# A change to a kernel

A Trainium2 kernel in Tile. Each change is traced through the code before it is run; then its result is given, and at the end why.

## The inputs

From the reference program:

~~~python
D_MODEL = 1024
BATCH = 1
SEQ = 512
DEPTH = 1
N_MEM = 256
RMS_EPS = 1e-6
GN_EPS = 1e-5
ATT_HEADS = 8
ATT_HEAD_DIM = 64
ATT_WIDTH = ATT_HEADS * ATT_HEAD_DIM
ROT_DIM = ATT_HEAD_DIM // 4
ROPE_THETA = 500000.0
DILATED_PATTERNS = ((128, 1), (512, 4), (2048, 16))
RET_HEADS = 4
RET_HEAD_DIM = 128
RET_WIDTH = RET_HEADS * RET_HEAD_DIM
RET_CHUNK = 128
RET_ROPE_THETA = 10000.0
MIX_WIDTH = ATT_WIDTH + RET_WIDTH
IN_PROJ_WIDTH = 3 * ATT_WIDTH + 4 * RET_WIDTH
XATT_HEADS = 4
XATT_HEAD_DIM = D_MODEL // XATT_HEADS
FFN_HIDDEN = -(-(8 * D_MODEL) // (3 * 256)) * 256
GRID_W = 64
CTX_LEN = 256
EPS = 1e-6
N_MOD = 6
GDN_HEADS = 8
GDN_DK = 128
GDN_DV = 128
GDN_CONV = 5
GDN_CHUNK = 64
DT_MIN = 0.001
DT_MAX = 0.1
GDN_QKV_W = GDN_HEADS * (2 * GDN_DK + GDN_DV)
MLA_HEADS = 8
MLA_Q_LORA = 384
MLA_KV_LORA = 256
MLA_NOPE = 128
MLA_ROPE = 64
MLA_V = 128
MLA_QK = MLA_NOPE + MLA_ROPE
Q_BLOCK = 128
ROPE_THETA_2 = 10000.0
ROPE_AXIS = MLA_ROPE // 2
D_FF = 4 * D_MODEL
def setup_inputs(seed=0):
    out = dict(first_inputs(seed))
    for name, value in second_inputs(seed + 1).items():
        if name != "x":
            out[name + "_2"] = value
    return out
def setup_inputs(seed=0):
    import zlib
    import numpy as np
    out = dict(_drawn_inputs(seed))
    spreads = {}
    factors = {'ret_gn_g': 2.725,
     'ctx_2': 5.697,
     'b_mod_2': 7.742,
     'norm_attn_2': 8.0,
     'norm_mlp_2': 8.0,
     'gdn_out_norm_2': 8.0,
     'mla_q_a_norm_2': 8.0,
     'mla_kv_a_norm_2': 8.0,
     'w_uq_2': 2.993,
     'q_norm_2': 8.0,
     'k_norm_2': 8.0}
    for name, (base, spread) in spreads.items():
        noise = np.random.default_rng([zlib.crc32(name.encode()), seed]).standard_normal(out[name].shape)
        drawn = base * np.exp(spread * noise) if base else spread * noise
        out[name] = jnp.asarray(drawn.astype(out[name].dtype))
    for name, factor in factors.items():
        out[name] = (out[name] * factor).astype(out[name].dtype)
    return out
~~~

## The kernel

This version passes the check below. Parts that the changes do not touch are left out, as marked.

~~~python
import math
from contextlib import ExitStack
import numpy as np
import concourse.bass as bass
import concourse.tile as tile
from concourse import mybir
F32 = mybir.dt.float32
F32R = mybir.dt.float32r
BF = mybir.dt.bfloat16
AF = mybir.ActivationFunctionType
OP = mybir.AluOpType
AX = mybir.AxisListType
PSUM = bass.MemoryType.PSUM
P = 128
D = 1024
T = 512
NEG = -1.0e30
PHASE_A = dict(a=((4, 18), (2, 14)))
PHASE_B = dict(a=((3, 15), (2, 8)), w=((3, 4), (2, 7), (1.5, 4), (1, 3)))
PHASE_C = dict(a=((6, 6), (4, 4), (3, 3), (2, 3)), t=((3, 3), (2, 8)))
PHASE_D = dict(a=((4, 21), (2, 20)))
BANKS_A = dict(pt=2, sc=3, fl=1)
BANKS_B = dict(pt=2, sc=4)
BANKS_C = dict(pt=1, sc=3, pa=2)
# ... lines 25 to 28 left out
    def tab(rot, theta):
        inv = np.float32(theta) ** (-(np.arange(0, rot, 2, dtype=np.float32) / np.float32(rot)))
        ang = (pos[:, None] * inv[None, :].astype(np.float32)).astype(np.float64)
        return np.cos(ang).astype(np.float32), np.sin(ang).astype(np.float32)
    def tok(a):
        return np.ascontiguousarray(a.reshape(4, 128, -1).transpose(1, 0, 2))
# ... lines 35 to 63 left out
class Kernel:
    def __init__(self, ctx, tc, ap):
        self.ctx, self.tc, self.nc, self.ap = ctx, tc, tc.nc, ap
        e = ctx.enter_context
        self.const = e(tc.tile_pool(name="const", bufs=1))
        self.wp = e(tc.tile_pool(name="wp", bufs=2))
        self.xt = e(tc.tile_pool(name="xt", bufs=1))
        self.tmp = e(tc.tile_pool(name="tmp", bufs=2))
        self.fill_stack = ExitStack()
        self.fill = self.fill_stack.enter_context(tc.tile_pool(name="fill", bufs=1, side="right"))
        self.xs_stack = ExitStack()
        self.xs = self.xs_stack.enter_context(tc.tile_pool(name="xs", bufs=1))
        self.dram = e(tc.tile_pool(name="dram", bufs=1, space=bass.MemoryType.DRAM))
        self.pg = e(tc.tile_pool(name="pgp", bufs=2, space=PSUM))
# ... lines 78 to 80 left out
        self.mhalf = self.const.tile([128, 8], F32, name="mhalf")
        self.nc.gpsimd.memset(self.mhalf, -0.5)
    def psum(self, **banks):
        if getattr(self, "ps", None) is not None:
            self.ps_stack.close()
        self.ps_stack = ExitStack()
        self.ps = self.ps_stack.enter_context(self.tc.tile_pool(name="ps", bufs=1, space=PSUM, reuse_waits="tile"))
        self.banks = banks
    def bank(self, shape, tag):
        if tag == "pg":
            return self.pg.tile(shape, F32, name=tag)
        return self.ps.tile(shape, F32, name=tag, bufs=self.banks[tag])
    def phase(self, **sizes):
        if getattr(self, "pages", None) is not None:
            self.phase_stack.close()
        self.phase_stack = ExitStack()
        self.pages = None
        if sizes:
            self.pages = self.phase_stack.enter_context(self.tc.tile_pool(name="pages", bufs=1, reuse_waits="tile"))
        self.sizes = {k: sorted(v) for k, v in sizes.items()}
    def page(self, shape, dtype=F32, s="a"):
        n = 4 * math.prod(shape)
        for kib, bufs in self.sizes[s]:
            if n <= kib * 1024:
                tag = f"{s}{int(kib * 1024)}"
                return self.pages.tile([128] + list(shape), dtype, name=tag, tag=tag, bufs=bufs)
        raise ValueError(n)
    def load_const(self, name, shape, page=False):
        t = self.page(shape[1:]) if page else self.const.tile(shape, F32, name=name)
        self.nc.sync.dma_start(t, self.ap[name])
        return t
    def brow(self, src, n=D):
        t = self.page([n])
        a = bass.AP(tensor=src.tensor, offset=src.offset, ap=[[0, 128], [1, n]])
        self.nc.sync.dma_start(t, a)
        return t
    def split(self, hi, lo, src, scale=None):
        nc = self.nc
        if scale is None:
            nc.scalar.activation(hi, src, AF.Copy)
            nc.vector.tensor_tensor(lo, src, hi.bitcast(F32), op=OP.subtract)
        else:
            nc.scalar.activation(hi, src, AF.Copy, scale=scale)
            nc.vector.scalar_tensor_tensor(lo, src, scale, hi.bitcast(F32), op0=OP.mult, op1=OP.subtract)
    def weights(self, w, k0, kt, f0, fn, again=0):
# ... lines 126 to 128 left out
        for g in range(0, kt, kg):
            n = min(kg, kt - g)
            r0 = (k0 + g) * 128
            raw = self.wp.tile([128, n, fn], F32, name="wraw", bufs=2)
# ... lines 133 to 136 left out
            hi = self.wp.tile([128, n, fn], F32R, name="whi", bufs=2)
            lo = self.wp.tile([128, n, fn], F32R, name="wlo", bufs=2)
# ... lines 139 to 142 left out
    def mm3(self, out, a, b, start, stop):
        mm = self.nc.tensor.matmul
        mm(out, a[0], b[0], start=start, stop=False)
        mm(out, a[0], b[1], start=False, stop=False)
        mm(out, a[1], b[0], start=False, stop=stop)
    def rstd(self, ss, n, eps, tag="rstd"):
        g = self.nc.gpsimd
        w = ss.shape[1]
        t = self.tmp.tile([128, w], F32, name=tag + "m")
        g.tensor_scalar(t, ss, 1.0 / n, eps, op0=OP.mult, op1=OP.add)
        r = self.tmp.tile([128, w], F32, name=tag)
        g.tensor_tensor(r, t, self.mhalf[:, :w], op=OP.pow)
        return r
    def sumsq(self, src, tag="ss"):
        junk = self.tmp.tile([128, D], BF, name="junk", bufs=1)[:, :src.shape[-1]]
        ss = self.tmp.tile([128, 1], F32, name=tag)
        self.nc.scalar.activation(junk, src, AF.Square, accum_out=ss)
        return ss
    def xT_tiles(self, nk=8, n=T):
        hi = self.xt.tile([128, nk, n], F32R, name="xhi")
        lo = self.xt.tile([128, nk, n], F32R, name="xlo")
        return hi, lo
    def norm_T(self, xt, t, XT, gB):
        nc = self.nc
        r = self.rstd(self.sumsq(xt), D, 1e-6)
        xn = self.page([D])
        nc.vector.scalar_tensor_tensor(xn, xt, r, gB, op0=OP.mult, op1=OP.mult)
        for g in range(2):
            pt = self.bank([128, 4, 128], "pt")
            for k in range(4):
                nc.tensor.transpose(pt[:, k], xn[:, (4 * g + k) * 128:(4 * g + k + 1) * 128], self.ident)
            s = (slice(None), slice(4 * g, 4 * g + 4), slice(t * 128, t * 128 + 128))
            self.split(XT[0][s], XT[1][s], pt)
    def pre(self, g):
        gB = self.brow(g)
        XT = self.xT_tiles()
        for t in range(4):
            self.norm_T(self.x[t], t, XT, gB)
        return self.by_k(XT)
    def proj_tok(self, X, w, f0, nt=4, fn=256, W=None):
        kt = len(X)
        W = W or self.weights(w, 0, kt, f0, fn)
        for t2 in range(nt // 2):
            ps = self.bank([128, 2, fn], "pg")
            for i in range(2):
                t = 2 * t2 + i
                for k in range(kt):
                    a = [v[:, t * 128:t * 128 + 128] for v in X[k]]
                    self.mm3(ps[:, i], a, W[k], k == 0, k == kt - 1)
            yield t2, ps
    def proj_feat(self, X, w, f0, nf=2, n=T):
        kt = len(X)
        W = self.weights(w, 0, kt, f0, nf * 128)
        for f in range(nf):
            ps = self.bank([128, n], "pg")
            for k in range(kt):
                a = [v[:, f * 128:f * 128 + 128] for v in W[k]]
                self.mm3(ps, a, X[k], k == 0, k == kt - 1)
            yield f, ps
    def out_proj(self, YT, w, k0, sink):
        kt = len(YT)
        for c in range(4):
            ps = [self.bank([128, 256], ("sc", "pg")[t % 2]) for t in range(4)]
            W = []
            for g in range(0, kt, 4):
# ... lines 208 to 214 left out
                W = []
            for t in range(4):
                sink(c, t, ps[t])
    def post(self, g, add=None):
# ... lines 219 to 221 left out
        ss = [self.tmp.tile([128, 4], F32, name=f"yss{t}", bufs=1) for t in range(4)]
        def take(c, t, p):
            cs = slice(c * 256, c * 256 + 256)
            junk = self.tmp.tile([128, 256], BF, name="yjunk", bufs=1)
            if add is None:
                nc.scalar.activation(junk, p, AF.Square, accum_out=ss[t][:, c:c + 1])
                nc.vector.tensor_tensor(y[t][:, cs], p, gB[:, cs], op=OP.mult)
            else:
                a = add[t][:, cs]
                nc.vector.tensor_tensor(a, p, a, op=OP.add)
                nc.scalar.activation(junk, a, AF.Square, accum_out=ss[t][:, c:c + 1])
                nc.gpsimd.tensor_tensor(a, a, gB[:, cs], op=OP.mult)
        def end():
            for t in range(4):
                s1 = self.tmp.tile([128, 1], F32, name="yss")
                nc.vector.tensor_reduce(s1, ss[t], AX.X, OP.add)
                r = self.rstd(s1, D, 1e-6)
                nc.vector.scalar_tensor_tensor(self.x[t], y[t], r, self.x[t], op0=OP.mult, op1=OP.add)
        return take, end
    @staticmethod
    def by_k(XT):
        return [[v[:, k] for v in XT] for k in range(8)]
    def rope(self, v, tab, hn, half):
        nc = self.nc
        n = 2 * half
        for t0 in (0, 2):
            a, b = self.page([2, hn, n]), self.page([2, hn, n])
            vt = v[:, t0:t0 + 2]
            def tb(i, j):
                return tab[:, t0:t0 + 2, None, i:j].to_broadcast([128, 2, hn, j - i])
            nc.vector.tensor_tensor(a, vt[..., :n], tb(0, n), op=OP.mult)
            nc.vector.tensor_tensor(b[..., :half], vt[..., half:n], tb(n, n + half), op=OP.mult)
            nc.vector.tensor_tensor(b[..., half:], vt[..., :half], tb(n + half, 2 * n), op=OP.mult)
            nc.vector.tensor_tensor(vt[..., :n], a, b, op=OP.add)
    def to_feat(self, v, c0):
        pt = self.bank([128, 4, 128], "pt")
        for t in range(4):
            self.nc.tensor.transpose(pt[:, t], v[:, t, c0:c0 + 128], self.ident)
        r = self.page([512], F32R), self.page([512], F32R)
        self.split(r[0], r[1], pt.rearrange("p a b -> p (a b)"))
        return r
    def mixer(self):
        nc, ap = self.nc, self.ap
        XT = self.pre(ap["pre_mix_g"])
# ... lines 266 to 269 left out
        cnt = self.load_const("cnt", [128, 512], True)
        def proj(f0, func=AF.Copy):
            t = self.page([4, 256])
            for t2, ps in self.proj_tok(XT, w, f0):
                nc.scalar.activation(t[:, 2 * t2:2 * t2 + 2], ps, func)
            return t
        rg = [proj(3072 + c * 256, AF.Silu) for c in range(2)]
        def dilated(q, k, v, h0):
            for h in range(4):
# ... lines 279 to 283 left out
                den = self.tmp.tile([128, 4], F32, name="aden")
                for i in range(4):
# ... lines 286 to 290 left out
                    mx = self.tmp.tile([128, 1], F32, name="amx")
                    nc.vector.tensor_tensor_reduce(pr[:, :n], sc[:, :n], cmask[:, c0:], 1.0, NEG, OP.add, OP.max, accum_out=mx)
                    nm = self.tmp.tile([128, 1], F32, name="anm")
# ... lines 294 to 303 left out
                rd = self.tmp.tile([128, 4], F32, name="ard")
                nc.vector.reciprocal(rd, den)
                sq = self.page([4, 64])
                ss = self.tmp.tile([128, 4], F32, name="ass")
# ... lines 308 to 315 left out
        def retention(q, k, v, c):
            for hh in range(2):
# ... lines 318 to 334 left out
                mv = self.tmp.tile([128, 4, 2], F32, name="rmv")
                for t in range(4):
                    bs = self.tmp.tile([128, 6], F32, name="rbs")
                    nc.vector.bn_stats(bs, po[:, t])
                    nc.vector.bn_aggr(mv[:, t], bs)
                va = self.tmp.tile([128, 4], F32, name="rva")
                nc.gpsimd.tensor_scalar(va, mv[:, :, 1], 1e-5, None, op0=OP.add)
                r = self.tmp.tile([128, 4], F32, name="rr")
# ... lines 343 to 359 left out
        YT = self.xT_tiles()
# ... lines 361 to 368 left out
    def memory(self):
        nc, ap = self.nc, self.ap
        gB = self.brow(ap["mem_norm_g"])
        MT = [self.page([4, 256], F32R) for _ in range(4)]
# ... lines 373 to 382 left out
        M = [[MT[k // 4 * 2 + i][:, k % 4] for i in range(2)] for k in range(8)]
        w = ap["w_kv_mem"][0]
        K, V = [], []
        for h in range(4):
            W = self.weights(w, 0, 8, h * 256, 256)
# ... lines 388 to 394 left out
        for h in range(4):
            W = self.weights(w, 0, 8, D + h * 256, 256)
# ... lines 397 to 404 left out
    def cross(self):
        nc, ap = self.nc, self.ap
        K, V = self.memory()
        XT = self.pre(ap["pre_mem_g"])
        OT = []
        def queries(h):
            q = [self.page([2, 512], F32R) for _ in range(2)]
            for f, ps in self.proj_feat(XT, ap["w_q_mem"][0], h * 256):
                self.split(q[0][:, f], q[1][:, f], ps)
            return q
        def attend(h, q):
            pT = [self.page([2, 512], F32R) for _ in range(2)]
            pts = [self.bank([128, 4, 128], "pt") for _ in range(2)]
            for t2 in range(2):
# ... lines 419 to 423 left out
                mx = self.tmp.tile([128, 2], F32, name="xmx")
                nc.vector.tensor_reduce(mx, sc, AX.X, OP.max)
                nm = self.tmp.tile([128, 2], F32, name="xnm")
                nc.vector.tensor_scalar(nm, mx, -1.0 / 16, None, op0=OP.mult)
                p = self.page([2, 256])
                l = self.tmp.tile([128, 2], F32, name="xl")
                for i in range(2):
                    nc.scalar.activation(p[:, i], sc[:, i], AF.Exp, bias=nm[:, i:i + 1], scale=1.0 / 16, accum_out=l[:, i:i + 1])
                rl = self.tmp.tile([128, 2], F32, name="xrl")
# ... lines 433 to 455 left out
    def swiglu(self):
        nc, ap = self.nc, self.ap
        XT = self.pre(ap["pre_ffn_g"])
        w, wd = ap["w_gate_up"][0], ap["w_down"][0]
        y = [self.page([D]) for _ in range(4)]
        def hidden(f0, nf):
            out, sg = [], []
            for f, ps in self.proj_feat(XT, w, f0 * 128, nf):
                g = self.page([512])
                nc.scalar.activation(g, ps, AF.Silu)
                sg.append(g)
            for f, ps in self.proj_feat(XT, w, 2816 + f0 * 128, nf):
                nc.vector.tensor_tensor(sg[f], sg[f], ps, op=OP.mult)
                h = self.page([2, 512], F32R)
                self.split(h[:, 0], h[:, 1], sg[f])
                out.append([h[:, 0], h[:, 1]])
            return out
        def keep(c, t, p):
            nc.scalar.activation(y[t][:, c * 256:c * 256 + 256], p, AF.Copy)
        H = []
# ... lines 476 to 479 left out
        H = []
# ... lines 481 to 485 left out
    def dbg(self, name, t):
        if name in self.ap:
            self.nc.sync.dma_start(self.ap[name], t)
    def rows_T(self, srcs, tag, func=None, eng=None, pool=None):
        nc = self.nc
        n = sum(k for _, k in srcs)
        r = (pool or self.tmp).tile([128, 128], F32, name="rows" + (tag if pool else "r"), bufs=1)[:n]
# ... lines 493 to 501 left out
    def cols(self, srcs, tag, pool=None, eng=None):
        pt = self.rows_T(srcs, tag, None, eng, pool)
        c = (pool or self.const).tile([128, pt.shape[1]], F32, name=tag)
        self.nc.vector.tensor_copy(c, pt)
        return c
    def modulation_inputs(self):
        nc, ap = self.nc, self.ap
        pt = self.rows_T([(ap["c_2"], 8), (ap["c_ctx_2"], 8)], "crow", AF.Silu, nc.scalar, self.fill)
        cs = self.fill.tile([128, 8, 32], F32, name="cs")
        nc.gpsimd.memset(cs, 0.0)
        nc.vector.tensor_copy(cs[:, :, :2], pt.rearrange("p (v k) -> p k v", v=2))
        bm = self.cols([(ap["b_mod_2"], 48)], "bmod", self.fill, nc.scalar)
        self.mod_in = cs, bm
    def modulation(self):
        nc, ap = self.nc, self.ap
        cs, bm = self.mod_in
        mods = self.mods = self.const.tile([128, 48, 2], F32, name="mods")
        w = ap["w_mod_2"][0]
        self.modrow = {}
        for j in range(6):
            ps = self.bank([128, 256], "fl")
            for k in range(8):
                raw = self.fill.tile([128, 1024], F32, name="fraw", bufs=3)
# ... lines 525 to 527 left out
            m = self.fill.tile([128, 256], F32, name="fm")
# ... lines 529 to 536 left out
            if j in (2, 5):
                pr = self.bank([8, 128], "fl")
                nc.tensor.transpose(pr, mods[:, 8 * j:8 * j + 8, 0], self.ident)
                r = self.fill.tile([8, 128], F32, name="fr")
                nc.vector.tensor_copy(r, pr)
                d = self.modrow[j] = self.dram.tile([8, 128], F32, name=f"modrow{j}")
                nc.scalar.dma_start(d, r)
    def gain_shift(self, g, sh, sc, v, tag):
        a = self.const.tile([128, 8], F32, name=tag)
        self.nc.vector.scalar_tensor_tensor(a, self.mods[:, sc * 8:sc * 8 + 8, v], 1.0, g, op0=OP.add, op1=OP.mult)
        return a, self.mods[:, sh * 8:sh * 8 + 8, v]
# ... lines 548 to 567 left out
    def prepare(self):
# ... lines 569 to 572 left out
        self.hc = self.hc_stack.enter_context(self.tc.tile_pool(name="hc", bufs=1, side="right", reuse_waits="tile"))
        def cols(srcs, tag):
            return self.cols([(ap[nm], n) for nm, n in srcs], tag, None, nc.scalar)
# ... lines 576 to 579 left out
        HC = [self.hc.tile([128, 4, 256], F32R, name="hc", tag=f"hc{i}") for i in range(4)]
# ... lines 581 to 593 left out
        self.sel = con.tile([64, 16], F32R, name="sel16")
        s0 = self.tmp.tile([64, 16], F32, name="sel0", bufs=1)
        nc.scalar.dma_start(s0, ap["sel16"])
        nc.scalar.activation(self.sel, s0, AF.Copy)
        self.ones = con.tile([128, 1], F32, name="ones")
        nc.gpsimd.memset(self.ones, 1.0)
        self.idb = con.tile([128, 128], BF, name="idb")
# ... lines 601 to 603 left out
        self.msk = con.tile([128, 2, 128], BF, name="gmask")
        nc.vector.tensor_scalar(self.msk, tri[:, :2], -1.0, -NEG, op0=OP.add, op1=OP.mult)
    def second(self):
# ... lines 607 to 610 left out
        HC = self.HC
        XT = self.xT_tiles()
        xd = self.dram.tile([T, D], F32, name="xd")
        self.store_x(xd)
        self.mod_T(self.x, *self.gsx, lambda k: [XT[i][:, k] for i in range(2)])
        H = self.by_k(XT)
# ... lines 617 to 619 left out
        self.hb = self.hb_stack.enter_context(self.tc.tile_pool(name="hb", bufs=1, side="right", reuse_waits="tile"))
# ... lines 621 to 623 left out
        GD = self.dram.tile([8, 128, 512], F32, name="gd")
        def gates(j, take):
            for f in range(4):
                for i, ps in self.proj_feat(H, w, 4832 + 1024 * j + f * 256):
                    p = self.page([512])
                    nc.scalar.activation(p, ps, AF.Sigmoid)
                    take(2 * f + i, p)
        def tail():
            self.latent = self.mla_latent(H, HC, w)
            gates(0, lambda i, p: nc.scalar.dma_start(GD[i], p))
        OD = self.gdn(H, HC, w, tail)
# ... lines 635 to 637 left out
        MD = self.mla(*self.latent)
        SM = {}
# ... lines 640 to 645 left out
        def branch(src, wb, gate):
            X = []
# ... lines 648 to 660 left out
        def gate0(i):
            p = self.page([512])
            nc.sync.dma_start(p, GD[i])
            return p
        A = branch(OD, "w_branch_gdn_2", gate0)
        B = branch(MD, "w_branch_mla_2", SM.__getitem__)
        Y = []
# ... lines 668 to 673 left out
        def residual(m):
            mB = self.brow(self.modrow[m])
            def sink(c, t, ps):
                cs = slice(c * 256, c * 256 + 256)
                u = self.page([256])
                nc.vector.tensor_tensor(u, ps, mB[:, cs], op=OP.mult)
                nc.gpsimd.tensor_tensor(self.x[t][:, cs], self.x[t][:, cs], u, op=OP.add)
            return sink
        self.out_proj(Y, ap["w_out_2"][0], 0, residual(2))
        XT = self.xT_tiles()
        self.mod_T(self.x, *self.gsm, lambda k: [XT[i][:, k] for i in range(2)])
        H = self.by_k(XT)
        sink = residual(5)
        k0 = 0
        for n in (12, 12, 8):
            R = []
# ... lines 690 to 699 left out
    def rope2(self, v, tab, n):
        nc = self.nc
        a, b = self.page([n, 64]), self.page([n, 64])
        v4, b4 = (x.rearrange("p t (s h i) -> p t s h i", s=2, h=2) for x in (v, b))
        si = tab[:, :, 64:].rearrange("p t (s h i) -> p t s h i", s=2, h=2)
        nc.vector.tensor_tensor(a, v, tab[:, :, :64], op=OP.mult)
        for h in range(2):
            nc.vector.tensor_tensor(b4[:, :, :, h], v4[:, :, :, 1 - h], si[:, :, :, h], op=OP.mult)
        nc.vector.tensor_tensor(v, a, b, op=OP.add)
    def mla_latent(self, H, HC, w):
# ... lines 710 to 713 left out
        rot = con.tile([128, 64], F32, name="rotg")
        nm = ap["k_norm_2"]
        nc.sync.dma_start(rot, bass.AP(tensor=nm.tensor, offset=nm.offset + 128, ap=[[0, 128], [1, 64]]))
        ropx = con.tile([128, 4, 128], F32, name="ropx")
        nc.sync.dma_start(ropx, ap["ropx"])
        Z = [self.page([704]) for _ in range(6)]
        for f0, fn in ((0, 256), (256, 256), (512, 192)):
            W = self.weights(w, 0, 8, 4128 + f0, fn)
# ... lines 722 to 725 left out
        kr = con.tile([128, 6, 64], F32, name="kr")
        ssr = con.tile([128, 6], F32, name="ssr")
        CQ = [con.tile([128, 2, 512], F32R, name="cq", tag=f"inv{k}") for k in range(3)]
        CKV = [[self.hc.tile([128, 768], F32R, name="ckv", tag=f"hc{2 * k + i}") for i in range(2)] for k in range(2)]
        for t in range(6):
# ... lines 731 to 736 left out
            junk = self.tmp.tile([128, D], BF, name="junk", bufs=1)
# ... lines 738 to 752 left out
        ropq = con.tile([128, 512], F32, name="ropq", tag="ropx")
        nc.scalar.dma_start(ropq, ap["ropq"])
        gq = con.tile([128, 1], F32, name="gq")
# ... lines 756 to 760 left out
    def mla(self, CQ, CKV, kr, ssr, ropq):
        nc, ap = self.nc, self.ap
        act, dve, mm = nc.scalar.activation, nc.vector, nc.tensor.matmul
        gq, gk = self.gains
        MD = self.dram.tile([8, 128, 512], F32, name="md")
# ... lines 766 to 770 left out
        KR = self.page([2, 768], F32R)
# ... lines 772 to 777 left out
        def roots(parts, n, extra, eps, tag):
            pq = self.bank([128, n], "pt")
            for t in range(n):
                for i, v in enumerate(parts):
                    d = v.shape[0]
                    mm(pq[:, t:t + 1], v[:, t * 128:t * 128 + 128], self.ones[:d], start=i == 0, stop=i == len(parts) - 1)
            ss = self.tmp.tile([128, n], F32, name=tag + "s")
            if extra is None:
                dve.tensor_copy(ss, pq)
            else:
                dve.tensor_tensor(ss, pq, extra, op=OP.add)
            return self.rstd(ss, *eps, tag)
        VP, WP = {}, {}
        def inputs(h):
            if h % 2 == 0:
                WP[0] = self.weights(ap["w_ukv_2"][0], 0, 2, h * 256, 512)
            W = self.weights(ap["w_uq_2"][0], 0, 3, h * 192, 256, 64)
# ... lines 795 to 797 left out
            QN = self.page([2, 512], F32R)
# ... lines 799 to 808 left out
            QR = self.page([2, 512], F32R)
            self.split(QR[:, 0], QR[:, 1], f)
            rq = roots([sqn, sqr[:64]], 4, None, (1, 192e-6), "mq")
            nrq = self.tmp.tile([128, 4], F32, name="mnq")
            nc.gpsimd.tensor_scalar(nrq, rq, -1.0, None, op0=OP.mult)
            KT = self.page([2, 768], F32R)
# ... lines 815 to 843 left out
        def attend(h, QN, QR, rq, nrq, KT, rkB):
            V = VP.pop(h)
            o = self.page([512], s="t")
            for t2 in range(2):
                p2 = []
                for i in range(2):
                    t = 2 * t2 + i
                    ts = slice(t * 128, t * 128 + 128)
                    m2 = self.tmp.tile([128, 2], F32, name="mm2", bufs=4)
# ... lines 853 to 859 left out
                    nm = self.tmp.tile([128, 1], F32, name="mnm", bufs=4)
                    dve.scalar_tensor_tensor(nm, m2[:, 0:1], m2[:, 1:2], nrq[:, t:t + 1], op0=OP.max, op1=OP.mult)
                    l = self.tmp.tile([128, 1], F32, name="ml2", bufs=4)
                    act(p, p, AF.Exp, bias=nm, scale=rq[:, t:t + 1], accum_out=l)
                    rl = self.tmp.tile([128, 1], F32, name="mrl", bufs=4)
# ... lines 865 to 867 left out
                PT = []
# ... lines 869 to 886 left out
    def gdn_gates(self, H, HC, w):
        nc, ap = self.nc, self.ap
        W = self.weights(w, 0, 8, 4096, 32)
        lg = self.page([768])
        for X, n, o in ((HC, 256, 0), (H, 512, 256)):
# ... lines 892 to 898 left out
        par = self.tmp.tile([128, 2, 16], F32, name="gpar", bufs=1)
        for i, nm in enumerate(("gdn_dt_bias_2", "gdn_a_log_2")):
            nc.sync.dma_start(par[:, i], bass.AP(tensor=ap[nm].tensor, offset=ap[nm].offset, ap=[[0, 128], [1, 16]]))
        C = [128, 6, 16]
        def bc(a):
            return a[:, None, :].to_broadcast(C)
        def new(n):
            return self.const.tile(C, F32, name=n)
        g = {n: new("g_" + n) for n in ("nb", "egc", "negc", "gl", "bd")}
        x, y, lb = (self.tmp.tile(C, F32, name=n, bufs=1) for n in ("gx", "gy", "gb"))
        nc.vector.tensor_copy(x, pt[:, :, :16])
        nc.vector.scalar_tensor_tensor(y, x, -1.0, x, op0=OP.mult, op1=OP.max)
        nc.scalar.activation(y, y, AF.Exp, scale=-1.0)
        nc.scalar.activation(y, y, AF.Ln, bias=1.0)
        nc.vector.scalar_tensor_tensor(lb, x, 0.0, y, op0=OP.min, op1=OP.subtract)
        nc.vector.tensor_tensor(x, pt[:, :, 16:], bc(par[:, 0]), op=OP.add)
        nc.vector.scalar_tensor_tensor(y, x, -1.0, x, op0=OP.mult, op1=OP.max)
        nc.scalar.activation(y, y, AF.Exp, scale=-1.0)
        nc.scalar.activation(y, y, AF.Ln, bias=1.0)
        nc.vector.scalar_tensor_tensor(x, x, 0.0, y, op0=OP.max, op1=OP.add)
# ... lines 919 to 926 left out
        gp = self.page([6, 64])
        nc.gpsimd.memset(gp, 0.0)
        for d in range(2):
            sl = slice(8 * d, 8 * d + 8)
            nc.vector.tensor_copy(gp[:, :, 8 * d:8 * d + 8], pc[:, d])
            nc.vector.tensor_copy(gp[:, :, 32 + 8 * d:40 + 8 * d], pc[:, d])
# ... lines 933 to 939 left out
        rg = self.const.tile([64, 768], F32R, name="rg")
        for a, n in ((0, 4), (4, 2)):
# ... lines 942 to 944 left out
            pr = pr.rearrange("p a b -> p (a b)")
            c = slice(a * 128, (a + n) * 128)
            nc.scalar.activation(rg[:, c], pr, AF.Copy)
            nc.vector.tensor_tensor(rg[32:, c], pr[32:], rg[32:, c].bitcast(F32), op=OP.subtract)
        g["rows"] = rg
        return g
    def gdn(self, H, HC, w, tail):
        nc, ap = self.nc, self.ap
        mm, act, dve = nc.tensor.matmul, nc.scalar.activation, nc.vector
        con = self.const
        sel, cw, onw, ones, idb, msk = self.sel, self.convw, self.onw, self.ones, self.idb, self.msk
        X, L, Y = (self.hb.tile([128, 32, 32], F32, name="inv", tag=f"inv{k}") for k in range(3))
        tm = [con.tile([128, 136], F32, name=f"invt{v}") for v in range(2)]
        nc.gpsimd.memset(X, 0.0)
        def conv(ps, tile):
            raw, acc = (self.page([sum(p.shape[1] for p in ps)]) for _ in range(2))
            o = 0
            for p in reversed(ps):
                n = p.shape[1]
                act(raw[:, o:o + n], p, AF.Copy)
                act(acc[:, o:o + n], p, AF.Copy, scale=cw[:, 48 + tile:49 + tile])
                for i in (0, 1, 3, 4):
                    wi = cw[:, 24 * i + tile:24 * i + tile + 1]
# ... lines 968 to 971 left out
                o += n
            act(acc, acc, AF.Silu)
            return acc, raw
        def product(W, X, f, n, tag):
            ps = self.bank([128, n], tag)
            for k in range(8):
                self.mm3(ps, [v[:, f * 128:f * 128 + 128] for v in W[k]], X[k], k == 0, k == 7)
            return ps
        def ahead(f0):
            W = self.weights(w, 0, 8, f0, 256)
            return W, [product(W, HC, f, 256, "sc") for f in range(2)]
        def feat(f0, both, first=None):
            W, pc = first or (None, None)
            W = W or self.weights(w, 0, 8, f0, 256)
            for f in range(2):
                r = [product(W, H, f, 512, "pg")]
                if both:
                    r.append(pc[f] if pc else product(W, HC, f, 256, "pg"))
                yield r
        def turn(src, dst, n=6):
            for a, m in ((0, min(n, 4)), (4, n - 4)):
                if m > 0:
                    pt = self.bank([128, m, 128], "pt")
                    for t in range(m):
                        nc.tensor.transpose(pt[:, t], src[:, (a + t) * 128:(a + t) * 128 + 128], self.ident)
                    act(dst[:, a:a + m], pt, AF.Copy)
        OD = self.dram.tile([8, 128, 512], F32, name="od")
        def inputs(pair):
# ... lines 1000 to 1007 left out
            for c, raw in kc:
                kt = self.page([6, 128])
                turn(c, kt)
                ss = self.tmp.tile([128, 6], F32, name="kss")
                for t in range(6):
                    act(raw[:, t * 128:t * 128 + 128], kt[:, t], AF.Square, accum_out=ss[:, t:t + 1])
                r.append(self.rstd(ss, 1, 1e-6, "krs"))
                ktok.append(kt)
# ... lines 1016 to 1022 left out
            for q, sq in qc:
                qT.append(q)
                act(sq, q, AF.Square)
                pq = self.bank([128, 4], "pt")
                for t in range(4):
                    mm(pq[:, t:t + 1], sq[:, t * 128:t * 128 + 128], ones, start=True, stop=True)
                s1 = self.tmp.tile([128, 4], F32, name="qss")
                dve.tensor_copy(s1, pq)
# ... lines 1031 to 1036 left out
        def states(pair, qT, sq_, kT, ktok, vtok):
            h0 = 2 * pair
            E, M = {}, {}
            for h in range(2):
                pg = [self.bank([128, n, 128], "sc") for n in (2, 4)]
                pk = self.bank([128, 4, 128], "sc")
                for c in range(6):
                    k = kT[h][:, c]
                    mm(pg[c >= 2][:, c - 2 * (c >= 2)], k, k, start=True, stop=True)
                    if c >= 2:
                        mm(pk[:, c - 2], k, qT[h][:, (c - 2) * 128:(c - 1) * 128], start=True, stop=True)
                for d in range(2):
                    i = d * 8 + h0 + h
                    ec, e = self.page([2, 128], s="w"), self.page([4, 128], s="w")
                    for a, n in ((0, 2), (2, 4)):
                        pe = self.bank([128, n, 128], "sc" if a else "pt")
                        pf = pe.rearrange("p a b -> p (a b)")
                        mm(pf, sel[:, i:i + 1].to_broadcast([64, 128]), g["rows"][:, a * 128:(a + n) * 128], start=True, stop=False)
                        mm(pe, idb, msk[:, d, None, :].to_broadcast([128, n, 128]), start=False, stop=True)
                        for c in range(n):
                            act((e if a else ec)[:, c], pe[:, c], AF.Exp, bias=g["nb"][:, a + c, i:i + 1])
                    m = self.page([6, 128], s="w")
                    dve.tensor_tensor(m[:, :2], ec, pg[0], op=OP.mult)
                    dve.tensor_tensor(m[:, 2:], e, pg[1], op=OP.mult)
                    dve.tensor_tensor(e, e, pk, op=OP.mult)
                    for b in range(4):
                        q = 32 * (2 * d + b // 2)
                        act(X[q:q + 32, 12 * h + b % 2:12 * h + 12:2], m[32 * b:32 * b + 32, :, 32 * b:32 * b + 32], AF.Copy)
                    E[h, d], M[h, d] = e, m
            dve.transpose(L[:64], X[:64].rearrange("p n i -> p i n"))
            dve.transpose(L[64:].rearrange("p a b -> p b a"), X[64:].rearrange("p n i -> p i n"))
            nc.gpsimd.memset(Y, 0.0)
            nc.gpsimd.memset(Y.rearrange("p a b -> p (a b)")[:, ::33], 1.0)
            for j in range(31):
                n = 31 - j
                vs = [(v, (j + 2 - v) // 2, slice(v, j + 1, 2)) for v in range(min(2, j + 1))]
                for v, w, b in vs:
                    t_ = tm[v][:, :n * w].rearrange("p (a b) -> p a b", a=n)
                    dve.tensor_tensor(t_, L[:, j + 1:, j:j + 1].to_broadcast([128, n, w]), Y[:, j:j + 1, b].to_broadcast([128, n, w]), op=OP.mult)
                for v, w, b in vs:
                    t_ = tm[v][:, :n * w].rearrange("p (a b) -> p a b", a=n)
                    dve.tensor_tensor(Y[:, j + 1:, b], Y[:, j + 1:, b], t_, op=OP.subtract)
            R1, R2 = X, L
            dve.transpose(R1.rearrange("p n b -> p b n"), Y.rearrange("p a b -> p b a"))
            dve.transpose(R2.rearrange("p n a -> p a n"), Y)
            def blk(b):
                return slice(32 * b, 32 * b + 32)
            D2 = range(2)
            pairs = [[(2 * p + d, 2 * p + 1 - d) for p in D2] for d in D2]
            h1 = [slice(64 * d, 64 * d + 64) for d in D2]
            h2 = h1[::-1]
            for h in D2:
                m, TT = [M[h, d] for d in D2], [self.page([6, 64], s="w") for d in D2]
                for d in D2:
                    Rt, Ru = (R1, R2) if d == 0 else (R2, R1)
                    def diag(R, b):
                        q = 32 * (2 * d + b // 2)
                        return R[q:q + 32, 12 * h + b % 2:12 * h + 12:2]
                    for b in range(4):
                        act(m[d][blk(b), :, blk(b)], diag(Ru, b), AF.Copy)
                    for b in ((0, 1, 2), (3, 2, 1))[d]:
                        act(TT[d][blk(b), :, blk(b % 2)], diag(Rt, b), AF.Copy)
                    z = (0, 1) if d == 0 else (3, 0)
                    act(TT[d][blk(z[0]), :, blk(z[1])], diag(Rt, z[0]), AF.Copy, scale=0.0)
                pa, P = [self.bank([128, 6, 32], "sc") for d in D2], [self.page([6, 32], s="w") for d in D2]
                for c in range(6):
                    for p in D2:
                        for d in D2:
                            b1, b2 = pairs[d][p]
                            mm(pa[d][blk(b2), c], m[d][blk(b1), c, blk(b2)], TT[d][blk(b1), c, blk(b1 % 2)], start=True, stop=True)
                for d in D2:
                    for b1, b2 in pairs[d]:
                        dve.tensor_copy(P[d][blk(b2)], pa[d][blk(b2)])
                pb = [self.bank([128, 6, 64], "sc") for d in D2]
                for c in range(6):
                    for d in D2:
                        b1, b2 = pairs[d][d]
                        mm(pb[d][blk(b2), c, 32:], m[d][blk(b2), c, blk(b2)], P[d][blk(b2), c], start=True, stop=True)
                for c in range(6):
                    for p in D2:
                        for d in D2:
                            b1, b2 = pairs[d][p]
                            mm(pb[d][blk(b1), c, :32], P[d][blk(b2), c], m[d][blk(b2), c, blk(b2)], start=True, stop=True)
                for d in D2:
                    b1, b2 = pairs[d][d]
                    dve.tensor_scalar(TT[d][blk(b2), :, blk(b1 % 2)], pb[d][blk(b2), :, 32:], -1.0, None, op0=OP.mult)
                    for b1, b2 in pairs[d]:
                        act(m[d][blk(b1), :, blk(b2)], pb[d][blk(b1), :, :32], AF.Copy, scale=-1.0)
                pa, P = [self.bank([128, 6, 64], "sc") for d in D2], [self.page([6, 64], s="w") for d in D2]
                for c in range(6):
                    for d in D2:
                        mm(pa[d][h2[d], c], m[d][h1[d], c, h2[d]], TT[d][h1[d], c], start=True, stop=True)
                for d in D2:
                    dve.tensor_copy(P[d][h2[d]], pa[d][h2[d]])
                pb = [self.bank([128, 6, 64], "sc") for d in D2]
                for c in range(6):
                    for d in D2:
                        mm(pb[d][h1[d], c], P[d][h2[d], c], m[d][h2[d], c, h2[d]], start=True, stop=True)
                for d in D2:
                    act(m[d][h1[d], :, h2[d]], pb[d][h1[d]], AF.Copy, scale=-1.0)
            S = self.page([4, 128], s="w")
            O = [self.page([4, 128], s="w") for h in range(2)]
            for s in range(6):
                st = []
                for h in range(2):
                    cs = (s, (1, 0, 5, 4, 3, 2)[s])
                    st.append([(d, cs[d], d * 8 + h0 + h, S[:, 2 * h + d]) for d in range(2)])
                kv = [self.bank([128, 2, 2, 128], "sc") for h in range(2)]
                po = [None, None]
                r, vd, vn, u = ({} for _ in range(4))
                for h in range(2):
                    for d, c, i, St in st[h]:
                        if s:
                            mm(kv[h][:, d, 0], kT[h][:, c], St, start=True, stop=True)
                        if s >= 2:
                            mm(kv[h][:, d, 1], qT[h][:, (c - 2) * 128:(c - 1) * 128], St, start=True, stop=True)
                for h in range(2):
                    for d, c, i, St in st[h]:
                        r[h, d] = vtok[h][:, c]
                        if s:
                            r[h, d] = self.hb.tile([128, 128], F32, name="gr", bufs=4)
                            dve.scalar_tensor_tensor(r[h, d], kv[h][:, d, 0], g["negc"][:, c, i:i + 1], vtok[h][:, c], op0=OP.mult, op1=OP.add)
                        if s >= 2:
                            u[h, d] = self.hb.tile([128, 128], F32, name="gou", bufs=4)
                            act(u[h, d], kv[h][:, d, 1], AF.Copy, scale=g["egc"][:, c, i:i + 1])
                for h in range(2):
                    for d, c, i, St in st[h]:
                        mm(kv[h][:, d, 0], M[h, d][:, c], r[h, d], start=True, stop=True)
                for h in range(2):
                    for d, c, i, St in st[h]:
                        if s < 5:
                            vd[h, d] = self.hb.tile([128, 128], F32, name="gvd", bufs=4)
                            dve.tensor_scalar(vd[h, d], kv[h][:, d, 0], g["bd"][:, c, i:i + 1], None, op0=OP.mult)
                        if s >= 2:
                            vn[h, d] = self.hb.tile([128, 128], F32, name="gvn", bufs=4)
                            act(vn[h, d], kv[h][:, d, 0], AF.Copy)
                for h in range(2):
                    po[h] = self.bank([128, 2, 2, 128], "sc")
                    for d, c, i, St in st[h]:
                        if s < 5:
                            mm(po[h][:, d, 1], ktok[h][:, c], vd[h, d], start=True, stop=True)
                    for d, c, i, St in st[h]:
                        if s >= 2:
                            mm(po[h][:, d, 0], E[h, d][:, c - 2], vn[h, d], start=True, stop=True)
                for h in range(2):
                    for d, c, i, St in st[h]:
# ... lines 1183 to 1186 left out
                    for d, c, i, St in st[h]:
                        if s >= 2:
                            o = O[h][:, c - 2]
                            if s >= 4:
                                nc.gpsimd.tensor_tensor(o, o, u[h, d], op=OP.add)
                                dve.tensor_tensor(o, o, po[h][:, d, 0], op=OP.add)
                            else:
                                dve.tensor_tensor(o, u[h, d], po[h][:, d, 0], op=OP.add)
            return O
        def output(pair, O, sq_):
            h0 = 2 * pair
            zp = []
            for ps, in feat(3072 + pair * 256, False):
                z = self.page([512])
                act(z, ps, AF.Silu)
                zp.append(z)
            for h in range(2):
                o = O[h]
                t4 = [self.tmp.tile([128, 4], F32, name=f"on{j}") for j in range(3)]
                for t in range(4):
                    junk = self.tmp.tile([128, D], BF, name="junk", bufs=1)[:, :128]
                    act(junk, o[:, t], AF.Square, accum_out=t4[0][:, t:t + 1])
                dve.tensor_tensor(t4[1], sq_[h], sq_[h], op=OP.mult)
                dve.tensor_tensor(t4[1], t4[1], t4[0], op=OP.mult)
# ... lines 1211 to 1222 left out
        for pair in range(4):
            O = states(pair, *inp)
            sq_ = inp[1]
            if pair < 3:
                inp = inputs(pair + 1)
            else:
                tail()
            output(pair, O, sq_)
        return OD
    def load_x(self, src, pages=True):
        self.x = [self.page([D]) if pages else self.xs.tile([128, D], F32, name=f"x{t}") for t in range(4)]
        for t in range(4):
            self.nc.sync.dma_start(self.x[t], src[t * 128:t * 128 + 128])
    def store_x(self, dst):
        for t in range(4):
            self.nc.scalar.dma_start(dst[t * 128:t * 128 + 128], self.x[t])
def build(ctx, tc, ap, stages=("mixer",)):
    ctx.enter_context(tc.manual_schedule(engines={mybir.EngineType.SP}))
    K = Kernel(ctx, tc, ap)
# ... lines 1242 to 1251 left out
_INS = [
# ... lines 1253 to 1258 left out
_STAGES = ("mixer", "cross", "swiglu", "second")
def kernel(**inputs):
# ... lines 1261 to 1268 left out
    for name, a in arrays.items():
        ap[name.split("_", 1)[1]] = nc.dram_tensor(name, a.shape, mybir.dt.from_np(a.dtype), kind="ExternalInput").ap()
    ap["out"] = nc.dram_tensor("out_0_dram", (1, T, D), F32, kind="ExternalOutput").ap()
# ... lines 1272 to 1276 left out
~~~

## The check

Each version is built for the chip and then run in the instruction-level simulator with its race detector on. The run must end, and the outputs must be finite and agree with the reference within bounds. A version can fail by a data race, a semaphore race, a deadlock, NaN or inf, wrong values, a read of memory that it has not written, or a refusal by the build. The simulator fills memory that was never written with NaN and refuses most reads of bytes that still belong to an earlier tile. Tile gives a tile its slot at its first write; tiles of one tag take their slots in the order in which the code first writes them, while other ready work may be reordered; a deadlock over slots is found when the kernel is built.

## Change 1, to the kernel above

~~~diff
--- before.py
+++ after.py
@@ -1036,6 +1036,10 @@
             return qT, sq_, kT, ktok, vtok
         def states(pair, qT, sq_, kT, ktok, vtok):
             h0 = 2 * pair
+            D2 = range(2)
+            lane = {(h, d): slice(12 * h + 6 * d, 12 * h + 6 * d + 6) for h in D2 for d in D2}
+            def blk(b):
+                return slice(32 * b, 32 * b + 32)
             E, M = {}, {}
             for h in range(2):
                 pg = [self.bank([128, n, 128], "sc") for n in (2, 4)]
@@ -1060,11 +1064,13 @@
                     dve.tensor_tensor(m[:, 2:], e, pg[1], op=OP.mult)
                     dve.tensor_tensor(e, e, pk, op=OP.mult)
                     for b in range(4):
-                        q = 32 * (2 * d + b // 2)
-                        act(X[q:q + 32, 12 * h + b % 2:12 * h + 12:2], m[32 * b:32 * b + 32, :, 32 * b:32 * b + 32], AF.Copy)
+                        xb, mb = X[blk(b), lane[h, d]], m[blk(b), :, blk(b)]
+                        if d == 0:
+                            act(xb, mb, AF.Copy)
+                        else:
+                            dve.transpose(xb, mb)
                     E[h, d], M[h, d] = e, m
-            dve.transpose(L[:64], X[:64].rearrange("p n i -> p i n"))
-            dve.transpose(L[64:].rearrange("p a b -> p b a"), X[64:].rearrange("p n i -> p i n"))
+            dve.transpose(L, X.rearrange("p n i -> p i n"))
             nc.gpsimd.memset(Y, 0.0)
             nc.gpsimd.memset(Y.rearrange("p a b -> p (a b)")[:, ::33], 1.0)
             for j in range(31):
@@ -1079,61 +1085,58 @@
             R1, R2 = X, L
             dve.transpose(R1.rearrange("p n b -> p b n"), Y.rearrange("p a b -> p b a"))
             dve.transpose(R2.rearrange("p n a -> p a n"), Y)
-            def blk(b):
-                return slice(32 * b, 32 * b + 32)
-            D2 = range(2)
             pairs = [[(2 * p + d, 2 * p + 1 - d) for p in D2] for d in D2]
             h1 = [slice(64 * d, 64 * d + 64) for d in D2]
             h2 = h1[::-1]
+            V, TT, pa, P, pb = ([None, None] for _ in range(5))
             for h in D2:
-                m, TT = [M[h, d] for d in D2], [self.page([6, 64], s="w") for d in D2]
-                for d in D2:
-                    Rt, Ru = (R1, R2) if d == 0 else (R2, R1)
-                    def diag(R, b):
-                        q = 32 * (2 * d + b // 2)
-                        return R[q:q + 32, 12 * h + b % 2:12 * h + 12:2]
-                    for b in range(4):
-                        act(m[d][blk(b), :, blk(b)], diag(Ru, b), AF.Copy)
-                    for b in ((0, 1, 2), (3, 2, 1))[d]:
-                        act(TT[d][blk(b), :, blk(b % 2)], diag(Rt, b), AF.Copy)
-                    z = (0, 1) if d == 0 else (3, 0)
-                    act(TT[d][blk(z[0]), :, blk(z[1])], diag(Rt, z[0]), AF.Copy, scale=0.0)
-                pa, P = [self.bank([128, 6, 32], "sc") for d in D2], [self.page([6, 32], s="w") for d in D2]
+                V[h] = [[R[:, lane[h, d]] for R in ((R1, R2), (R2, R1))[d]] for d in D2]
+                pa[h] = self.bank([128, 6, 32], "sc")
                 for c in range(6):
                     for p in D2:
                         for d in D2:
                             b1, b2 = pairs[d][p]
-                            mm(pa[d][blk(b2), c], m[d][blk(b1), c, blk(b2)], TT[d][blk(b1), c, blk(b1 % 2)], start=True, stop=True)
+                            mm(pa[h][blk(b2), c], M[h, d][blk(b1), c, blk(b2)], V[h][d][0][blk(b1), c], start=True, stop=True)
+                P[h] = self.page([6, 32], s="w")
+                dve.tensor_copy(P[h], pa[h])
+            for h in D2:
+                TT[h] = self.page([6, 64], s="w")
                 for d in D2:
-                    for b1, b2 in pairs[d]:
-                        dve.tensor_copy(P[d][blk(b2)], pa[d][blk(b2)])
-                pb = [self.bank([128, 6, 64], "sc") for d in D2]
+                    b1, b2 = pairs[d][d]
+                    nc.gpsimd.memset(TT[h][blk(b1), :, blk(b2 % 2)], 0.0)
+                    for b in (b1, b2):
+                        nc.gpsimd.tensor_copy(TT[h][blk(b), :, blk(b % 2)], V[h][d][0][blk(b)])
+                    for b in range(4):
+                        act(M[h, d][blk(b), :, blk(b)], V[h][d][1][blk(b)], AF.Copy)
+                pb[h], pz = (self.bank([128, 6, 32], "sc") for _ in D2)
                 for c in range(6):
                     for d in D2:
                         b1, b2 = pairs[d][d]
-                        mm(pb[d][blk(b2), c, 32:], m[d][blk(b2), c, blk(b2)], P[d][blk(b2), c], start=True, stop=True)
+                        mm(pz[blk(b2), c], V[h][d][1][blk(b2), c], P[h][blk(b2), c], start=True, stop=True)
                 for c in range(6):
                     for p in D2:
                         for d in D2:
                             b1, b2 = pairs[d][p]
-                            mm(pb[d][blk(b1), c, :32], P[d][blk(b2), c], m[d][blk(b2), c, blk(b2)], start=True, stop=True)
+                            mm(pb[h][blk(b1), c], P[h][blk(b2), c], V[h][d][1][blk(b2), c], start=True, stop=True)
                 for d in D2:
                     b1, b2 = pairs[d][d]
-                    dve.tensor_scalar(TT[d][blk(b2), :, blk(b1 % 2)], pb[d][blk(b2), :, 32:], -1.0, None, op0=OP.mult)
+                    dve.tensor_scalar(TT[h][blk(b2), :, blk(b1 % 2)], pz[blk(b2)], -1.0, None, op0=OP.mult)
                     for b1, b2 in pairs[d]:
-                        act(m[d][blk(b1), :, blk(b2)], pb[d][blk(b1), :, :32], AF.Copy, scale=-1.0)
-                pa, P = [self.bank([128, 6, 64], "sc") for d in D2], [self.page([6, 64], s="w") for d in D2]
+                        act(M[h, d][blk(b1), :, blk(b2)], pb[h][blk(b1)], AF.Copy, scale=-1.0)
+            for h in D2:
+                pa[h] = self.bank([128, 6, 64], "sc")
                 for c in range(6):
                     for d in D2:
-                        mm(pa[d][h2[d], c], m[d][h1[d], c, h2[d]], TT[d][h1[d], c], start=True, stop=True)
-                for d in D2:
-                    dve.tensor_copy(P[d][h2[d]], pa[d][h2[d]])
-                pb = [self.bank([128, 6, 64], "sc") for d in D2]
+                        mm(pa[h][h2[d], c], M[h, d][h1[d], c, h2[d]], TT[h][h1[d], c], start=True, stop=True)
+                P[h] = self.page([6, 64], s="w")
+                dve.tensor_copy(P[h], pa[h])
+            for h in D2:
+                pb[h] = self.bank([128, 6, 64], "sc")
                 for c in range(6):
                     for d in D2:
-                        mm(pb[d][h1[d], c], P[d][h2[d], c], m[d][h2[d], c, h2[d]], start=True, stop=True)
+                        mm(pb[h][h1[d], c], P[h][h2[d], c], M[h, d][h2[d], c, h2[d]], start=True, stop=True)
                 for d in D2:
-                    act(m[d][h1[d], :, h2[d]], pb[d][h1[d]], AF.Copy, scale=-1.0)
+                    act(M[h, d][h1[d], :, h2[d]], pb[h][h1[d]], AF.Copy, scale=-1.0)
             S = self.page([4, 128], s="w")
             O = [self.page([4, 128], s="w") for h in range(2)]
             for s in range(6):
~~~

### Trace

1. The diff, in order.
 - `D2` and `blk` move to the top of `states`, where `lane` is new; `lane[h, d]` is six lanes from 12h+6d.
 - The fill of `X` is now by quadrant b and lane, with `dve.transpose` for d=1.
 - One whole-tile transpose `X` to `L` replaces two half-tile ones.
 - `V` views of `R1`/`R2` replace the copies of diagonals as matmul operands.
 - `pa`, `P`, `TT`, `pb` become one tile per head, holding both directions. `pz` is a new "sc" bank.
 - The `TT` zeros and diagonals move to GpSimd.
 - The 64-wide stage shares banks by head as well.

2. Names. `lane`, `blk` and `D2` are bound before the first loop. `V, TT, pa, P, pb = ([None, None] for _ in range(5))` unpacks five separate lists. `pb[h], pz = (self.bank(...) for _ in D2)` yields two tiles. `b1, b2` are rebound by the inner `for b1, b2 in pairs[d]`, but only after the `tensor_scalar` has used them, and the next d assigns them afresh.

3. Does the lane packing cover the same 24 lanes? h=0,d=0 gives 0..5; h=0,d=1 gives 6..11; h=1 gives 12..17 and 18..23. Quadrants are b=0..3. That makes 4×24 = 96 blocks, the same number as before (4 quadrants of 2h×6c×2). No two (h, d, b, c) collide.

4. Orientation of `L`. The block transpose gives out[n, i, p] = in[p, i, n], so the old first half gives L[n,a,b] = X[p=b,n,i=a] = m[b,a] for d=0. The old second half wrote the view "p b a", so L[n,a,b] = m[a,b] for d=1.
 New d=0: X[p,n,i] = m[p,i], and the common transpose gives L[n,a,b] = m[b,a]. New d=1: `dve.transpose(xb, mb)` gives X[p,n,i] = m[i,p], and then L[n,a,b] = X[b,n,a] = m[a,b]. Both directions agree with the old form.
 `xb` and `mb` are both [32, 6, 32], so the six 32×32 blocks are lane by lane, with the same start quadrant on both sides.

5. What do lanes 24..31 hold? For pair 0 they are zero by `nc.gpsimd.memset(X, 0.0)`, so `Y` stays the identity there. `R1 = X` then holds the identity in those lanes, and in pair 1 `L` holds it too. The elimination reads only `L[:, j+1:, j:j+1]`, strictly below the diagonal, which is zero. Those lanes stay finite and are never used.

6. `V`. `R1[a,n,b]` = Y[n,a,b] and `R2[b,n,a]` = Y[n,a,b]. Old d=0 used Rt=R1, Ru=R2, and d=1 swapped them. `((R1, R2), (R2, R1))[d]` puts Rt in `V[h][d][0]` and Ru in `V[h][d][1]`. `R[:, lane[h, d]]` is [128, 6, 32], and block b now sits in quadrant b, so `V[..][blk(b), c]` is the diagonal block itself.

7. First product. `pairs[0]` = (0,1),(2,3) and `pairs[1]` = (1,0),(3,2). `pa[h][blk(b2), c]` takes b2=1,3 from d=0 and 0,2 from d=1: all four quadrants are written, so `dve.tensor_copy(P[h], pa[h])` reads no unwritten word. The operands M[blk(b1)] and V[blk(b1)] share a row group. M's off-diagonal block has not been replaced at this point. V holds what the old `TT` diagonal copy held.

8. Can sharing a bank between directions collide? The matmuls are (row 0, col 1), (row 1, col 0), (row 2, col 3), (row 3, col 2): different row tiles in one bank. The Trainium skill's PSUM page quotes a vendor warning against different row tiles in one bank, while its measured collision between row tiles is in one bank × quadrant, and different quadrants of one bank measured clean for engine pairs. Here each quadrant has exactly one row tile. The earlier kernel also sent rows 0 and 2 into one bank at quadrants 1 and 3, and passed the same race detector. The `start=True` clearing works per bank × quadrant, and each output is one matmul, so no partial sum can be lost.

9. Would `pb` and `pz` meet in a quadrant? `pz` takes b2 = 1 (row 1) and b2 = 2 (row 2). `pb` takes quadrant 0 from row 1, 2 from row 3, 1 from row 0, 3 from row 2. Quadrant 1 would have had two row tiles in one shared bank; `pz` is a separate live tile, so it has another bank. Only `pz[blk(b2)]` for 1 and 2 is read, so its unwritten quadrants 0 and 3 are never touched.

10. `TT[h]` coverage. d=0: (b1,b2)=(0,1): the memset covers blk 0 columns 32..63; diagonals go in blk 0 columns 0..31 and blk 1 columns 32..63; `pz` fills blk 1 columns 0..31. d=1: (3,2): the memset covers blk 3 columns 0..31; diagonals go in blk 3 columns 32..63 and blk 2 columns 0..31; `pz` fills blk 2 columns 32..63. All eight blocks are written, the zeros where old `z` = (0,1) and (3,0) put them. GpSimd touches only SBUF here (`TT`, `V`), which is legal.

11. Second products. `pz` uses V[1][blk(b2)] as stationary, equal to the old m diagonal; `pb` uses P[blk(b2)] against the same block. Then M's diagonals and within-half off-diagonals are written by `act`. `M[h, d][h1[d], c, h2[d]]` stays original until the last `act`. In the 64-wide stage d=0 goes from rows 0..63 to partitions 64..127 and d=1 the other way, so `pa[h]` is whole before its copy and each quadrant has one row tile. Signs match the old: `tensor_scalar` by -1.0 and two copies with scale -1.0.

12. Slots. "sc" in `BANKS_B` has 4: pa0, pa1, pb0, pz0; then pb1 and pz1 reuse pa0 and pa1, whose last reader is the copy to `P`. The 64-wide pa0, pa1 reuse pb0 and pz0, read by `act` and `tensor_scalar`, and the last pb0, pb1 reuse pb1 and pz1. No waiter's holder needs a later tile.
 Pages: `P` [6,32] is 768 bytes in w1024 (3 slots, 2 needed). `TT` and `P` [6,64] are 1536 bytes: TT0, TT1, P0, P1 fill exactly 4 slots, all first written in that order. w2048 (4 E, S, 2 O = 7) and w3072 (4 M) are unchanged.

13. Lifetimes of `X` and `L`. PE, ACT and GpSimd now read `V` directly until the second stage ends; the next pair's `act(xb, ...)` and `dve.transpose(xb, ...)` overwrite `X`. These are accesses to the same pool tiles, so Tile orders write after read. `X` is written by two engines in disjoint lanes, then read by the transpose on all of them, again tracked.

14. Weighing. No fault was found. Left-out lines (`inputs`, the state update in `states`) are not touched by the change. The riskiest new access is four row tiles in the shared `pa[h]` bank, closed by `pa[h][blk(b2), c]` giving each quadrant one row tile; next is `dve.transpose(xb, mb)`, closed by step 4. The forecast is a pass.

Verdict before the run: it passes the check (chance of passing: 88 in 100).

### Result

The version passed the check.

## Why change 1 passed

A near version failed with a data race:

~~~text
PsumBankConflict: PSUM bank conflict (core 0): PE WRITE(sc_10033) and the earlier PE WRITE(sc_10033) both use PSUM bank 7, partitions 32-63, and nothing orders them: the earlier instruction is PE instruction #6435 and engine PE is only synchronized with PE instructions through #6401. PSUM collision: two Tensor Engine matmuls from different row tiles (stationary operands at SBUF partitions 32 and 0, tiling mode 32x32) write the same PSUM bank quadrant (partitions 32-63 and 32-63) without ordering. The PE array runs different row tiles of one tiling mode concurrently; on trn2 this is NRT error 1004 (PSUM_COLLISION) at 4 or more fp32 columns per matmul and silently wrong sums at 1-2 columns.
[cut]
~~~

From that version to this one:

~~~diff
--- before.py
+++ after.py
@@ -1109,19 +1109,19 @@
                     for b in range(4):
                         act(M[h, d][blk(b), :, blk(b)], V[h][d][1][blk(b)], AF.Copy)
-                pb[h] = self.bank([128, 6, 64], "sc")
+                pb[h], pz = (self.bank([128, 6, 32], "sc") for _ in D2)
                 for c in range(6):
                     for d in D2:
                         b1, b2 = pairs[d][d]
-                        mm(pb[h][blk(b2), c, 32:], V[h][d][1][blk(b2), c], P[h][blk(b2), c], start=True, stop=True)
+                        mm(pz[blk(b2), c], V[h][d][1][blk(b2), c], P[h][blk(b2), c], start=True, stop=True)
                 for c in range(6):
                     for p in D2:
                         for d in D2:
                             b1, b2 = pairs[d][p]
-                            mm(pb[h][blk(b1), c, :32], P[h][blk(b2), c], V[h][d][1][blk(b2), c], start=True, stop=True)
+                            mm(pb[h][blk(b1), c], P[h][blk(b2), c], V[h][d][1][blk(b2), c], start=True, stop=True)
                 for d in D2:
                     b1, b2 = pairs[d][d]
-                    dve.tensor_scalar(TT[h][blk(b2), :, blk(b1 % 2)], pb[h][blk(b2), :, 32:], -1.0, None, op0=OP.mult)
+                    dve.tensor_scalar(TT[h][blk(b2), :, blk(b1 % 2)], pz[blk(b2)], -1.0, None, op0=OP.mult)
                     for b1, b2 in pairs[d]:
-                        act(M[h, d][blk(b1), :, blk(b2)], pb[h][blk(b1), :, :32], AF.Copy, scale=-1.0)
+                        act(M[h, d][blk(b1), :, blk(b2)], pb[h][blk(b1)], AF.Copy, scale=-1.0)
             for h in D2:
                 pa[h] = self.bank([128, 6, 64], "sc")
~~~

The easiest break was putting both products of both directions into one PSUM tile per head. The rule comes from the message: two matmuls from different row tiles of one tiling mode may not write the same bank quadrant without ordering.

In the near version, `mm(pb[h][blk(b2), c, 32:], ...)` for d=0 has (b1, b2) = (0, 1), so row tile 32 writes partitions 32-63. `mm(pb[h][blk(b1), c, :32], P[h][blk(b2), c], ...)` for d=1 with (1, 0) sends row tile 0 to the same partitions. Separate columns do not help, and the message names exactly rows 32 and 0 on partitions 32-63. Likewise, by the code, rows 64 and 96 would meet in partitions 64-95 (not named by the message).

This version writes the first of these two products through `mm(pz[blk(b2), c], ...)`, with `pb[h], pz = (self.bank([128, 6, 32], "sc") for _ in D2)` giving two live tiles, hence two banks. Each quadrant of `pb[h]` then has one row tile. The old kernel kept the directions in separate `pb[d]` tiles, which protected the same products.

The skill's vendor quotation forbids different row tiles in one bank at the same time, whatever the quadrant; its measurement and the message speak of bank and quadrant. `pa[h]` and `pb[h]` still put four row tiles in one bank, so the pass does not settle that on a chip.

The trace in hindsight. The forecast was right. No step's conclusion is found false. Two steps have an order wrong, with no effect on the verdict: in step 11 the code writes M's diagonals before the `pz` and `pb` matmuls, not after them, and those matmuls read `V` and `P`, not M; in step 12 `pz` is first written before `pb`, so each `pz` takes its slot ahead of its `pb`. Step 9 decided it: it put row 1 and row 0 both on quadrant 1 of a shared tile and closed the risk with the separate `pz`, which the near version's message confirms. It left out quadrant 2, where rows 2 and 3 would meet the same way. Step 14 names `pa[h]` and `dve.transpose(xb, mb)` as riskiest, though the near run broke at `pb`. The simulator pass settles the orientation doubts of steps 4 and 6 and the coverage of step 10; the build settles the slots of step 12. Step 12 takes `PHASE_B` and `BANKS_B` as in force; the lines that select them are left out. Step 8's doubt about row tiles in different quadrants of one bank is settled for the simulator only.

To carry over. When tiled matmuls of two directions are merged into one PSUM tile, list the row tile that writes each bank quadrant; disjoint columns do not separate two different row tiles there.
